# A change to a kernel

A Trainium2 kernel in Tile for eight cores. Each change is traced through the code before it is run; then its result is given, and at the end why.

## The inputs

From the reference program:

~~~python
D_MODEL = 2048
BATCH = 1
SEQ = 256
DEPTH = 1
D_MIX = D_MODEL
HEAD_DIM = 128
N_Q_HEADS = 8
N_KV_HEADS = 2
GROUP = N_Q_HEADS // N_KV_HEADS
ATTN_W = N_Q_HEADS * HEAD_DIM
LRU_W = D_MIX - ATTN_W
LRU_BLOCKS = 8
LRU_BW = LRU_W // LRU_BLOCKS
LRU_C = 8.0
CONV_W = 4
CONV_LEFT = 2
D_FF = 5632
PLE_DIM = 256
GRID_W = 64
ROPE_THETA = 10000.0
AXIS_DIM = HEAD_DIM // 2
Q_BLOCK = 128
EPS = 1e-6
IN_COLS = ATTN_W + 2 * N_KV_HEADS * HEAD_DIM + 2 * LRU_W
kernel_name = "hymba_style_bidir_attn_rglru_macaron_layer"
~~~

The reference program's inputs, by name, type and shape, before any split over the cores:

~~~text
x: bfloat16 [1, 256, 2048]
p: bfloat16 [1, 1, 256, 256]
norm_ffn1: bfloat16 [1, 2048]
w1_ffn1: bfloat16 [1, 2048, 5632]
w3_ffn1: bfloat16 [1, 2048, 5632]
w2_ffn1: bfloat16 [1, 5632, 2048]
norm_mix: bfloat16 [1, 2048]
w_in: bfloat16 [1, 2048, 3584]
q_norm: bfloat16 [1, 128]
k_norm: bfloat16 [1, 128]
conv_w: bfloat16 [1, 4, 1024]
conv_b: bfloat16 [1, 1024]
lru_wa: bfloat16 [1, 2, 8, 128, 128]
lru_ba: bfloat16 [1, 2, 8, 128]
lru_wi: bfloat16 [1, 2, 8, 128, 128]
lru_bi: bfloat16 [1, 2, 8, 128]
lru_lambda: bfloat16 [1, 2, 1024]
w_out: bfloat16 [1, 2048, 2048]
norm_ffn2: bfloat16 [1, 2048]
w1_ffn2: bfloat16 [1, 2048, 5632]
w3_ffn2: bfloat16 [1, 2048, 5632]
w2_ffn2: bfloat16 [1, 5632, 2048]
norm_ple: bfloat16 [1, 2048]
w_ple_gate: bfloat16 [1, 2048, 2048]
w_ple_proj: bfloat16 [1, 256, 2048]
norm_final: bfloat16 [2048]
~~~

## The kernel

This version passes the check below. Parts that the changes do not touch are left out, as marked.

~~~python
import math
import numpy as np
import concourse.bass as bass
from concourse import mybir
BF = mybir.dt.bfloat16
F16 = mybir.dt.float16
F32 = mybir.dt.float32
F32R = mybir.dt.float32r
AF = mybir.ActivationFunctionType
OP = mybir.AluOpType
AX = mybir.AxisListType
A8 = ("core_a", "core_b", "hbm")
EPS = 1e-6
S = 2.0 ** -7
SM = 2.0 ** -4
RC = math.sqrt(2048.0)
def input_shard_spec():
    col = (None, None, A8)
    return {
        "w1_ffn1": col, "w3_ffn1": col, "w2_ffn1": (None, A8, None),
        "w1_ffn2": col, "w3_ffn2": col, "w2_ffn2": col,
        "w_out": col, "w_ple_gate": col, "w_ple_proj": col,
# ... lines 23 to 29 left out
def _rope_tables():
    tok = np.arange(256)
    inv = (10000.0 ** (-np.arange(0, 64, 2, dtype=np.float32) / 64)).astype(np.float32)
    ang = np.concatenate([(tok // 64)[:, None].astype(np.float32) * inv, (tok % 64)[:, None].astype(np.float32) * inv], axis=1)
    c, s = np.cos(ang).astype(np.float32), np.sin(ang).astype(np.float32)
    cc = np.repeat(c, 2, axis=1)
    ss = np.stack([-s, s], axis=-1).reshape(256, 128)
    tab = np.stack([cc, ss], axis=1).reshape(2, 128, 2, 128).transpose(1, 0, 2, 3)
    return np.ascontiguousarray(tab).astype(np.float16)
XC = [(0, 2), (2, 2), (4, 2), (6, 2), (8, 2), (10, 2), (12, 2), (14, 2)]
def kernel(tc, ins, outs):
    nc = tc.nc
    out = outs[0]
    ins = {k: (v if isinstance(v, bass.AP) else v[tuple(slice(None) for _ in v.shape)]) for k, v in ins.items()}
    V, A, P, T = nc.vector, nc.scalar, nc.gpsimd, nc.tensor
    def dve(out_, a, s1, op0, s2=None, op1=None):
        if op1 is None:
            return V.tensor_scalar(out_, a, s1, None, op0)
        return V.tensor_scalar(out_, a, s1, s2, op0, op1)
    dep = mybir.DependencyInfo(mybir.DependencyClass.Sync, mybir.DependencyReason.DATA)
    def after(a, b):
        tc.add_manual_dep(a.ins, b.ins.name, dep, reason="pace")
    queue = []
    def ld(dst, src, pace=None, hold=None):
        d = nc.sync.dma_start(out=dst, in_=src)
        if pace and len(queue) >= pace:
            after(d, queue[-pace])
        if hold is not None:
            after(d, hold)
        queue.append(d)
        return d
    from contextlib import ExitStack
    with ExitStack() as es:
# ... lines 63 to 66 left out
        fp = es.enter_context(tc.sbuf_pool(name="fp", bufs=10))
        pp = es.enter_context(tc.psum_pool(name="pp", bufs=8))
        es.enter_context(tc.manual_schedule(engines={mybir.EngineType.PE, mybir.EngineType.SP, mybir.EngineType.Pool}))
        def ps(shape=(128, 512), dt=F32):
            return pp.tile(list(shape), dt, name="ps", tag="ps")
        def sb(name, shape, dt=F32, tag=None):
            return ap.tile(list(shape), dt, name=name, tag=tag or name)
# ... lines 74 to 76 left out
        xo = sb("xo", (128, 2, 256), BF)
        ld(xo[:], ins["x"][0].rearrange("(t p) d -> p t d", p=128))
        idb = sb("idb", (128, 128), BF)
        P.memset(idb[:], 0.0)
        P.affine_select(out=idb[:], in_=idb[:], compare_op=OP.not_equal, fill=1.0, base=0, pattern=[[-1, 128]], channel_multiplier=1)
        vr0 = sb("vr0", (2, 128), BF)
        nc.scalar.dma_start(out=vr0[:], in_=ins["norm_ffn1"].rearrange("o (k p) -> (o k) p", p=128))
        def load_half(n, half, c, pace=None, hold=None, hold1=None):
            w1, w3 = ins[f"w1_ffn{n}"][0], ins[f"w3_ffn{n}"][0]
            lo, hi = (0, 384) if half == 0 else (384, 704)
            k0, nk = XC[c] if half == 0 else (4 * c, 4)
            W = hi - lo
            t = wp.tile([128, nk, 2, W], BF, name=f"wu{n}{half}{c}", tag=f"wu{half}{c}")
            for m, w in enumerate((w1, w3)):
                i, r0 = k0 // 8, k0 % 8
                src = w.rearrange("(r i p) f -> p i r f", i=2, p=128)[:, i, r0:r0 + nk, lo:hi]
                ld(t[:, :, m, :], src, pace, hold if m == 0 else hold1)
            return t
        wu1a = [load_half(1, 0, 0)]
        win = ins["w_in"][0].rearrange("(r i p) f -> p i r f", i=2, p=128)
        wi = sb("wi", (128, 2, 8, 448), BF)
        ones = sb("ones", (128, 128))
# ... lines 99 to 105 left out
        idr = sb("idr", (128, 128), F32R)
        A.copy(idr[:], idb[:])
        idh = sb("idh", (128, 128), F16)
        A.copy(idh[:], idb[:])
        up = sb("up", (128, 260), F16)
        V.memset(up[:, 0:2], 0.0)
        V.memset(up[:, 258:260], 0.0)
        g8 = [list(range(8))]
        G = [sb(f"G{b}", (128, 8, 256), F16) for b in range(6)]
        X1 = [[sb(f"X1{i}{t}", (128, 8, 128), F16) for t in range(2)] for i in range(2)]
        FO = [sb(f"FO{t}", (128, 8, 128)) for t in range(2)]
        S4 = [sb(f"S4{t}", (128, 8, 1)) for t in range(2)]
        MM = [[t[:].bitcast(F16)[:, 0:4, :].rearrange("p a f -> p (a f)").rearrange("p (r f) -> p r f", f=128) for t in tt] for tt in (FO, (G[0], G[2]))]
# ... lines 119 to 122 left out
        SS = [sb(f"SS{i}", (128, 8, 2)) for i in range(3)] + [sb(f"SS3{t}", (128, 8, 1)) for t in range(2)]
        KV = sb("KV", (128, 8, 64), F16)
        KM = sb("KM", (128, 8, 64), F16)
        shared = [t[:] for t in (*G, *X1[0], *X1[1], *SS, *FO, *S4, KV, KM)]
        with tc.collective(replica_groups=g8, shared_outs=shared, sems=40) as cc:
            semn = [0]
            def bcast(dst, src, **kw):
                s_ = cc.sems[semn[0]]
                semn[0] += 1
                kw = kw or dict(repeat="R p f -> S p R f")
                inc = cc.remote_dma_broadcast_einops(dst, src, remote_sem=s_, **kw)
                tr = cc.last_trigger
                cc.wait_inc(s_, inc, acquire=[dst])
                return tr
            def rstd(ss_ap, name, n):
                rs = sb(f"rs{name}", (128, n), F32R if len(name) == 1 else F32)
                P.tensor_tensor(rs[:], ss_ap, mhalf[:, 0:n], OP.pow)
                return rs
            def rbcast(rs, name, mul=1.0):
                pr_ = ps()
                for t in range(2):
                    T.matmul(pr_[:, t * 128:(t + 1) * 128], lhsT=rs[:, t:t + 1].to_broadcast([128, 128]), rhs=idr[:], start=True, stop=True, skip_group_check=True)
                R = sb(f"R{name}", (128, 256), F32, "R1" if name == "1" else "R0")
                A.activation(R[:], pr_[:, 0:256], AF.Identity, scale=RC * mul)
                return R
            def act(psa, psb, R, g, np_=128, dup=False):
                a1 = fp.tile([128, 256], F32, name="a1", tag="f")
                V.tensor_tensor(a1[0:np_], psa, R[0:np_], OP.mult)
                th = fp.tile([128, 256], F32, name="th", tag="f")
                A.activation(th[0:np_], a1[0:np_], AF.Tanh, scale=0.5)
                br = fp.tile([128, 256], F32, name="br", tag="f")
                V.scalar_tensor_tensor(br[0:np_], psb, 0.5 * S, R[0:np_], OP.mult, OP.mult)
                s1 = fp.tile([128, 256], F32, name="s1", tag="f")
                V.scalar_tensor_tensor(s1[0:np_], th[0:np_], 1.0, a1[0:np_], OP.add, OP.mult)
                op = V.tensor_tensor(g[0:np_], s1[0:np_], br[0:np_], OP.mult)
                if dup:
                    op = V.tensor_tensor(g[64:128], s1[0:np_], br[0:np_], OP.mult)
                return op
            def up1(pa, w, k0, ks, hk, tt=(0, 1)):
                for t in tt:
                    for k in ks:
                        for j in range(3):
                            for m in range(2):
                                T.matmul(pa[j][:, m * 256 + t * 128:m * 256 + (t + 1) * 128], lhsT=w[:, k - k0, m, j * 128:(j + 1) * 128], rhs=hk[k][t],
                                         start=(k == 0 and m == 0 and t == 0), stop=(k == 15), skip_group_check=True)
            def upA(pa, wu, c, hk, tt=(0, 1)):
                k0, nk = XC[c]
                up1(pa, wu[c], k0, range(k0, k0 + nk), hk, tt)
            def up2(pb, w, k, j, hk):
                for m in range(2):
                    for t in range(2):
                        T.matmul(pb[:, m * 256 + t * 128:m * 256 + (t + 1) * 128], lhsT=w[:, k % 4, m, j * 128:(j + 1) * 128], rhs=hk[k][t],
                                 start=(k == 0 and m == 0 and t == 0), stop=(k == 15), skip_group_check=True)
            def pack(wb, c):
                w_ = wp.tile([128, 4, 2, 64], BF, name="wt", tag=f"wt{c}")
                P.tensor_copy(w_[:], wb[c][:, :, :, 256:320])
                return w_
            def up3(pt, wt, c, hk):
                for k in range(4 * c, 4 * c + 4):
                    for t in range(2):
                        T.matmul(pt[:, t * 128:(t + 1) * 128], lhsT=wt[:, k % 4].rearrange("p m f -> p (m f)"), rhs=hk[k][t], start=(k == 0 and t == 0), stop=(k == 15), skip_group_check=True)
            lasttr = [None]
            lastsm = [None]
            def resid(i, tt, pd, xprev, xprevg, xnew, mul, gmul, dst, dt, pst):
                t0, n = tt[0], len(tt)
                tk = slice(t0 * 128, (t0 + n) * 128)
                m = qp.tile([128, n, 128], dt, name="xm", tag="xm")
                mf = m[:].rearrange("p t f -> p (t f)")
                lasttr[0] = V.scalar_tensor_tensor(mf, pd, gmul[:, i:i + 1], xprevg[:, i, tk], OP.mult, OP.add)
                for t in range(n):
                    bcast(dst[i][t0 + t], m[:, t, :])
                V.scalar_tensor_tensor(xnew[:, i, tk], pd, mul, xprev[:, i, tk], OP.mult, OP.add)
                sq = qp.tile([128, 256], BF, name="sq", tag="sq")
                A.activation(sq[:, 0:n * 128], xnew[:, i, tk], AF.Square)
                def fin():
                    for t in range(n):
                        o_, st = pst(t0 + t)
                        T.matmul(o_, lhsT=sq[:, t * 128:(t + 1) * 128], rhs=onesb[:], start=(i == 0 and st), stop=(i == 1), skip_group_check=True)
                return fin
            def pair(pss):
                return lambda t: (pss[:, t:t + 1], t == 0)
            def share(sm, ssd, nm):
                bcast(ssd[:], sm[:])
                sst = sb(f"sst{nm}", (128, 2))
                V.tensor_reduce(sst[:], ssd[:].rearrange("p r t -> p t r"), AX.X, OP.add)
                return sst
            def stat(pss, ssd, nm):
                sm = sb(f"sm{nm}", (128, 2))
                lastsm[0] = dve(sm[:], pss[:, 0:2], 256 * EPS, OP.add)
                return share(sm, ssd, nm)
            def warm(n):
                pw = ps()
                for _ in range(n):
                    T.matmul(pw[:, 0:256], lhsT=wrm[:, 0:128], rhs=wrm[:, 0:256], start=True, stop=True, skip_group_check=True)
# ... lines 217 to 224 left out
            def xsend(i):
                for t in range(2):
                    tp_ = T.transpose(px[:, i, t, :], xo[:, t, i * 128:(i + 1) * 128], idb[:])
                m = tp.tile([128, 2, 128], F16, name="xm", tag="xm")
                for t in range(2):
                    xop[0] = dve(m[:, t, :], px[:, i, t, :], vf[:, i:i + 1], OP.mult)
                    if i == 0 and t == 1:
                        xop.append(xop[0])
                    bcast(X1[i][t], m[:, t, :])
                return tp_
# ... lines 235 to 238 left out
            for t in range(2):
                jk = qp.tile([128, 256], BF, name="jk", tag="sq")
# ... lines 241 to 248 left out
            for b in range(5):
                t = wp.tile([128, 2048], BF, name=f"wd1{b}", tag=f"wd{b}")
                ld(t[:], ins["w2_ffn1"][0, b * 128:(b + 1) * 128])
                wd1.append(t)
            t = wp.tile([128, 2048], BF, name="wd15", tag="wd5")
# ... lines 254 to 263 left out
            def vec(src, n):
                r = nrow[0]
                nc.gpsimd.dma_start(out=vr[r:r + n, :], in_=src)
                nrow[0] += n
                return r
# ... lines 269 to 276 left out
            NV = nrow[0]
# ... lines 278 to 308 left out
            def ld_in(i, n_, pace=None, hold=None, rr=slice(0, 8)):
                lo, n, off = offs[n_]
                ld(wi[:, i, rr, lo:lo + n], win[:, i, rr, bass.ds(off, n)], pace, hold)
            def ld_kv(i, pace, hold=None):
                for g in range(2):
                    ld(wi[:, i, :, 128 + 32 * g:160 + 32 * g], win[:, i, :, bass.ds(koff + 128 * g, 32)], pace, hold)
# ... lines 315 to 320 left out
            def ld_wo(c, pace=None, hold=None):
                ld(wo[:, c * 4:(c + 1) * 4, :], ins["w_out"][0, c * 512:(c + 1) * 512].rearrange("(k p) d -> p k d", p=128), pace, hold)
# ... lines 323 to 345 left out
            cp = sb("cp", (128, 2))
# ... lines 347 to 353 left out
            def rsum(i, tt):
                psm = ps()
                n = len(tt) * 128
                PR = PR0 if i == 0 else PR1[tt[0]]
                for r in range(8):
                    T.matmul(psm[:, 0:n], lhsT=idh[:], rhs=PR[:, r, :], start=(r == 0), stop=(r == 7), skip_group_check=True)
                if not pss1:
                    pss1.append(ps())
                return resid(i, tt, psm[:, 0:n], xT, xTg, x1, 0.5 / S, gm[:, 0, :], X1, F16, pair(pss1[0]))
            trs_ = []
            pd = [ps() for _ in range(4)]
            def dmm(o_, st, b, d, tk):
                T.matmul(o_, lhsT=wd1[b][:, d * 128:(d + 1) * 128], rhs=g1[b][:, tk], start=(b == 0 and st), stop=(b == 5), skip_group_check=True)
# ... lines 367 to 379 left out
            for t in range(2):
# ... lines 381 to 393 left out
                if t == 0:
                    ld_kv(1, None, lastev)
                    ld(lw[:, 0], ins["lru_wa"][0, :, 0].rearrange("d i j -> i d j"))
                    ld(lw[:, 1], ins["lru_wi"][0, :, 0].rearrange("d i j -> i d j"))
                    fin0 = rsum(0, (0, 1))
            ld_in(1, 1, None, lastev)
            TC = sb("TC", (128, 2, 2, 128))
            TS = sb("TS", (128, 2, 2, 128))
            for t in range(2):
                for m in range(2):
                    after(V.tensor_tensor(TC[:, t, m, :], tabs[:, t, 0, :], gq[:, m, :], OP.mult), lastev)
                    gsw = gq[:, m, :].rearrange("p (a b) -> p a b", b=2)[:, :, ::-1]
                    after(V.tensor_tensor(TS[:, t, m, :].rearrange("p (a b) -> p a b", b=2), tabs[:, t, 1, :].rearrange("p (a b) -> p a b", b=2), gsw, OP.mult), lastev)
            pq, pu, py, pkv = ps(), ps(), ps(), ps((128, 2, 64))
            def proj(i, what, rr=range(8), tt=(0, 1)):
                for t in tt:
                    for r in rr:
                        kw = dict(start=(i == 0 and r == 0 and t == 0), stop=(i == 1 and r == 7), skip_group_check=True)
                        xt, tk = X1[i][t][:, r, :], slice(t * 128, (t + 1) * 128)
                        if what == "u":
                            T.matmul(pu[:, tk], lhsT=wi[:, i, r, 192:320], rhs=xt, **kw)
                        elif what == "y":
                            T.matmul(py[:, tk], lhsT=wi[:, i, r, 320:448], rhs=xt, **kw)
                        elif what == "q":
                            T.matmul(pq[:, t * 256:t * 256 + 128], lhsT=xt, rhs=wi[:, i, r, 0:128], **kw)
                        else:
                            T.matmul(pkv[:, t, :], lhsT=xt, rhs=wi[:, i, r, 128:192], **kw)
            proj(0, "q")
            proj(0, "kv")
            proj(0, "u", tt=(0,))
            fin1b = rsum(1, (1,))
            proj(0, "u", tt=(1,))
            ld_in(0, 2, None, lasttr[0], slice(0, 4))
            fin0()
            fin1a()
            proj(1, "kv", tt=(0,))
            proj(1, "q", tt=(0,))
            fin1b()
            es2 = ExitStack()
            es2.enter_context(tc.manual_schedule(engines={mybir.EngineType.Activation, mybir.EngineType.DVE}))
            pqv = pq[:].rearrange("p (t f) -> p t f", t=2)
            KVt = KV[:].rearrange("p r (t f) -> p t r f", t=2)
            ssq = sb("ssq", (128, 4))
            def sums(m, src):
                for t in range(2):
                    jk2 = tp.tile([128, 128], BF, name="jk2", tag="jk2")
                    j_ = jk2[:] if m == 0 else jk2[:].rearrange("p (a b) -> p a b", b=32)
                    A.activation(j_, src(t), AF.Square, accum_out=ssq[:, m * 2 + t:m * 2 + t + 1])
            mq = [sb(f"mq{m}", (128, 2)) for m in range(2)]
            rq = [sb(f"rq{m}", (128, 2)) for m in range(2)]
            def rmsq(m):
                V.scalar_tensor_tensor(mq[m][:], ssq[:, 2 * m:2 * m + 2], 1.0 if m == 0 else 1.0 / 128, em[:, m, :], OP.mult, OP.add)
            def un(v):
                return v.rearrange("p t (a b) -> p t a b", b=2)
            def sw(v):
                return un(v)[:, :, :, ::-1]
            sst1 = stat(pss1[0], SS[1], "1")
            rs1 = rstd(sst1[:], "1", 2)
            proj(1, "u", tt=(0,))
            proj(1, "kv", tt=(1,))
            proj(1, "u", tt=(1,))
            for g in range(2):
                src = pkv[:, :, 32 * g:32 + 32 * g].unsqueeze(1).to_broadcast([128, 4, 2, 32])
                cKM = (A.copy if g else V.tensor_copy)(KM[:, 4 * g:4 * g + 4, :].rearrange("p s (t f) -> p s t f", t=2), src)
            proj(1, "q", tt=(1,))
            R1 = rbcast(rs1, "1", 1.0 / S)
            bcast(KV[:], KM[:], rearrange="R p S f -> S p R f")
            ld_in(0, 2, None, cKM, slice(4, 8))
            ld_in(1, 2)
            for c in range(4):
                ld_wo(c)
            wu2a = [load_half(2, 0, c, 6) for c in range(3)]
            gf0 = sb("gf0", (128, 256), BF)
            ld(gf0[:], ins["norm_final"].unsqueeze(0).to_broadcast([128, 256]))
            pin = sb("pin", (128, 2, 256), BF)
            ld(pin[:], ins["p"][0, 0].rearrange("(t p) d -> p t d", p=128))
            wpp = sb("wpp", (128, 2, 256), BF)
            ld(wpp[:], ins["w_ple_proj"][0].rearrange("(k p) d -> p k d", p=128))
            em = sb("em", (128, 2, 2))
            dve(em[:, 0, :], sst1[:], 128 * EPS * S * S / 2048, OP.mult)
            dve(em[:, 1, :], sst1[:], EPS * S * S / 2048, OP.mult)
            rv = sb("rv", (128, 2))
            dve(rv[:], rs1[:].bitcast(F32), SM * RC / S, OP.mult)
            t1 = sb("t1", (128, 2, 128), F32, "tabs")
            t2 = sb("t2", (128, 2, 2, 128))
            qr0 = sb("qr0", (128, 2, 128), F16)
            qr1 = sb("qr1", (128, 2, 128), F16)
            sums(0, lambda t: pqv[:, t, 0:128])
            V.tensor_tensor(up[:, 2:258], pu[:, 0:256], R1[:], OP.mult)
            puc = ps()
            for j in range(4):
                T.matmul(puc[:, 0:256], lhsT=dcw[:, j, :], rhs=up[:, j:j + 256], start=(j == 0), stop=(j == 3), skip_group_check=True)
            proj(0, "y", range(4))
            V.tensor_tensor(t1[:], pqv[:, :, 0:128], TC[:, :, 0, :], OP.mult)
            rmsq(0)
            t1k = sb("t1k", (128, 2, 128))
            P.tensor_tensor(t1k[:].rearrange("p t (r f) -> p t r f", f=32), KVt[:, :, 0:4, :], TC[:, :, 1, :].rearrange("p t (r f) -> p t r f", f=32), OP.mult)
            sums(1, lambda t: KVt[:, t, 0:4, :])
            for t in range(2):
                kp = KVt[:, t, 0:4, :].rearrange("p r (a b) -> p r a b", b=2)[:, :, :, ::-1]
                V.tensor_tensor(t2[:, 1, t].rearrange("p (r a b) -> p r a b", r=4, b=2), kp, TS[:, t, 1, :].rearrange("p (r a b) -> p r a b", r=4, b=2), OP.mult)
            V.tensor_tensor(un(t2[:, 0]), sw(pqv[:, :, 0:128]), un(TS[:, :, 0, :]), OP.mult)
            rmsq(1)
            V.tensor_tensor(qr1[:], t1k[:], t2[:, 1], OP.add)
            V.tensor_tensor(qr0[:], t1[:], t2[:, 0], OP.add)
            for m in (0, 1):
                P.tensor_tensor(rq[m][:], mq[m][:], mhalf[:, 0:2], OP.pow)
            es_, rnk = rq
            uh = sb("uh", (128, 256), F16)
            A.activation(uh[:], puc[:, 0:256], AF.Identity, bias=vv[:, r_cb:r_cb + 1])
            ptq, ptk = ps((128, 256), F16), ps()
            trs = sb("trs", (128, 2, 2, 256), F32)
            at = sb("at", (128, 2, 256), F32)
            tz = sb("tz", (128, 2, 256), F32)
            a2 = sb("a2", (128, 2, 256), F32)
            pz = [ps(), ps()]
            for m in range(2):
                for d in range(2):
                    T.matmul(pz[m][:, d * 256:(d + 1) * 256], lhsT=lw[:, m, d, :], rhs=uh[:], start=True, stop=True, skip_group_check=True)
            proj(0, "y", range(4, 8))
            for t in range(2):
                T.transpose(ptq[:, t * 128:(t + 1) * 128], qr0[:, t, :], idh[:])
            for m in range(2):
                for d in range(2):
                    A.activation(trs[:, m, d], pz[m][:, d * 256:(d + 1) * 256], AF.Tanh, bias=hb[:, 2 * m + d:2 * m + d + 1], scale=0.5)
            wz = sb("wz", (128, 2, 256), F32, "xT")
            dve(wz[:, 0], trs[:, 0, 0], cp[:, 0:1], OP.mult, cp[:, 0:1], OP.add)
            P.tensor_scalar(wz[:, 1], trs[:, 0, 1], cp[:, 1:2], cp[:, 1:2], OP.mult, OP.add)
            A.activation(at[:], wz[:], AF.Exp)
            A.activation(tz[:], wz[:], AF.Tanh, scale=-1.0)
            dgk = sb("dgk", (128, 2, 128), F16)
            for t in range(2):
                dve(dgk[:, t, :], idh[:], rnk[:, t:t + 1], OP.mult)
            proj(1, "y", tt=(0,))
            for t in range(2):
                T.matmul(ptk[:, t * 128:(t + 1) * 128], lhsT=qr1[:, t, :], rhs=dgk[:, t, :], start=True, stop=True, skip_group_check=True)
            qT = sb("qT", (128, 256), F16)
            V.tensor_copy(qT[:], ptq[:])
            kT = sb("kT", (128, 256), F16)
            V.tensor_copy(kT[:], ptk[:, 0:256])
            vs = sb("vs", (128, 2, 128), F16)
            for t in range(2):
                P.tensor_scalar(vs[:, t, :].rearrange("p (r f) -> p r f", f=32), KVt[:, t, 4:8, :], rv[:, t:t + 1], None, OP.mult)
            sqa = sb("sqa", (128, 2, 256), F32, "xTg")
            for d in range(2):
                P.tensor_tensor(sqa[:, d], at[:, d], at[:, d], OP.mult)
            proj(1, "y", tt=(1,))
            psc = [ps(), ps()]
            for t in range(2):
                T.matmul(psc[t][:, 0:256], lhsT=qT[:, t * 128:(t + 1) * 128], rhs=kT[:], start=True, stop=True, skip_group_check=True)
            warm(8)
            c0 = math.sqrt(2.0 / math.pi)
            yy = fp.tile([128, 256], F32, name="yy", tag="f")
            V.tensor_tensor(yy[:], py[:, 0:256], R1[:], OP.mult)
            mx = sb("mx", (128, 2))
            nm = sb("nm", (128, 2))
            V.tensor_reduce(mx[:, 0:1], psc[0][:, 0:256], AX.X, OP.max)
            V.scalar_tensor_tensor(nm[:, 0:1], mx[:, 0:1], -1.0, es_[:, 0:1], OP.mult, OP.mult)
            V.tensor_reduce(mx[:, 1:2], psc[1][:, 0:256], AX.X, OP.max)
            V.scalar_tensor_tensor(nm[:, 1:2], mx[:, 1:2], -1.0, es_[:, 1:2], OP.mult, OP.mult)
            pe = [sb(f"pe{t}", (128, 256), F16) for t in range(2)]
            sme = [sb(f"sme{t}", (128, 1)) for t in range(2)]
            for t in range(2):
                A.activation(pe[t][:], psc[t][:, 0:256], AF.Exp, bias=nm[:, t:t + 1], scale=es_[:, t:t + 1], accum_out=sme[t][:])
            yt = fp.tile([128, 256], F32, name="yt", tag="f")
            V.scalar_tensor_tensor(yt[:], yy[:], 0.044715 * c0, yy[:], OP.mult, OP.mult)
            yi = fp.tile([128, 256], F32, name="yi", tag="f")
            V.scalar_tensor_tensor(yi[:], yt[:], c0, yy[:], OP.add, OP.mult)
            ty = fp.tile([128, 256], F32, name="ty", tag="f")
            A.activation(ty[:], yi[:], AF.Tanh)
            mmt = [sb(f"mm{d}", (128, 256)) for d in range(2)]
            iu = [fp.tile([128, 256], F32, name=f"iu{d}", tag="f") for d in range(2)]
            ppT = [ps(), ps()]
            prT = [sb(f"prT{t}", (128, 2, 128), F16) for t in range(2)]
            gy = fp.tile([128, 256], F32, name="gy", tag="f")
            bx = [fp.tile([128, 256], F32, name=f"bx{d}", tag="f") for d in range(2)]
            P.tensor_tensor(iu[1][:], trs[:, 1, 1], uh[:], OP.mult)
            P.tensor_tensor(iu[1][:], iu[1][:], uh[:], OP.add)
            ma = [sb(f"ma{t}", (128, 128), F16) for t in range(2)]
            pav = [ps((128, 128)), ps((128, 128))]
            for t in range(2):
                ri = sb(f"ri{t}", (128, 1))
                V.reciprocal(ri[:], sme[t][:])
                dgr = sb(f"dgr{t}", (128, 128), F16)
                dve(dgr[:], idh[:], ri[:], OP.mult)
                for s_ in range(2):
                    T.matmul(ppT[t][:, s_ * 128:(s_ + 1) * 128], lhsT=pe[t][:, s_ * 128:(s_ + 1) * 128], rhs=dgr[:], start=True, stop=True, skip_group_check=True)
                warm(2)
                if t == 0:
                    for d in range(2):
                        V.scalar_tensor_tensor(a2[:, d], sqa[:, d], 1.0, tz[:, d], OP.add, OP.mult)
                        A.activation(mmt[d][:], a2[:, d], AF.Sqrt)
            def av(t):
                for s_ in range(2):
                    T.matmul(pav[t][:], lhsT=vs[:, s_, :], rhs=prT[t][:, s_, :], start=(s_ == 0), stop=(s_ == 1), skip_group_check=True)
            V.tensor_copy(prT[0][:].rearrange("p s f -> p (s f)"), ppT[0][:, 0:256])
            av(0)
            V.scalar_tensor_tensor(iu[0][:], trs[:, 1, 0], 1.0, uh[:], OP.add, OP.mult)
            V.tensor_copy(prT[1][:].rearrange("p s f -> p (s f)"), ppT[1][:, 0:256])
            warm(2)
            av(1)
            maop = [V.tensor_copy(ma[0][:], pav[0][:])]
            V.scalar_tensor_tensor(gy[:], ty[:], 1.0, yy[:], OP.add, OP.mult)
            maop.append(A.copy(ma[1][:], pav[1][:]))
            for t in range(2):
                bcast(MM[0][t], ma[t][:])
            wu2a.append(load_half(2, 0, 3, None, maop[0], maop[1]))
            hh = [fp.tile([128, 256], F32, name=f"hh{d}", tag="f") for d in range(2)]
            for d in range(2):
                V.tensor_tensor(bx[d][:], iu[d][:], mmt[d][:], OP.mult)
            V.tensor_tensor_scan(hh[0][:], at[:, 0], bx[0][:], 0.0, OP.mult, OP.add)
            V.tensor_tensor_scan(hh[1][:, ::-1], at[:, 1, ::-1], bx[1][:, ::-1], 0.0, OP.mult, OP.add)
            ml = [sb(f"ml{t}", (128, 128), F16) for t in range(2)]
            mlop = []
            for t in range(2):
                tk = slice(t * 128, (t + 1) * 128)
                hsum = fp.tile([128, 128], F32, name="hsum", tag="f")
                V.tensor_tensor(hsum[:], hh[0][:, tk], hh[1][:, tk], OP.add)
                mlop.append(V.scalar_tensor_tensor(ml[t][:], hsum[:], 0.25 * SM, gy[:, tk], OP.mult, OP.mult))
                bcast(MM[1][t], ml[t][:])
            wu2a.append(load_half(2, 0, 4, None, mlop[0], mlop[1]))
            x1g = sb("x1g", (128, 2, 256))
            for i in range(2):
                A.activation(x1g[:, i, :], x1[:, i, :], AF.Identity, scale=vv[:, r_f2 + i:r_f2 + i + 1])
            gf = sb("gf", (128, 256), F32, "R1")
            A.activation(gf[:], gf0[:], AF.Identity, scale=RC)
            es2.close()
            warm(10)
            po = [[ps((128, 128)) for t in range(2)] for i in range(2)]
            for n, t, i in ((n, t, i) for n in range(2) for t in range(2) for i in range(2)):
                for r in range(8):
                    T.matmul(po[i][t][:], lhsT=wo[:, n * 8 + r, i * 128:(i + 1) * 128], rhs=MM[n][t][:, r, :],
                             start=(n == 0 and r == 0), stop=(n == 1 and r == 7), skip_group_check=True)
            x2 = sb("x2r", (128, 2, 256), F32, "xT")
            pss2 = ps()
            fins = []
            for t in range(2):
                for i in range(2):
                    fins.append(resid(i, (t,), po[i][t][:], x1, x1g, x2, 1.0 / SM, gm[:, 1, :], X2, BF, pair(pss2)))
            wu2a += [load_half(2, 0, c, 4, lasttr[0] if c == 5 else None) for c in (5, 6, 7)]
            wu2b = [load_half(2, 1, c, 4) for c in range(4)]
            wd2 = [wp.tile([128, 8, 256], BF, name=f"wd2{b}", tag=f"wd{b}") for b in range(5)] + [wp.tile([128, 4, 256], BF, name="wd25", tag="wd5")]
            wr = ins["w2_ffn2"][0].rearrange("(r f) d -> f r d", r=8)
            wtl = ins["w2_ffn2"][0].rearrange("(a two f) d -> two f a d", two=2, f=704)
            def ld_wd2(b, pace=None, hold=None):
                if b < 5:
                    return ld(wd2[b][:], wr[b * 128:(b + 1) * 128], pace, hold)
                for h_ in range(2):
                    ld(wd2[5][h_ * 64:(h_ + 1) * 64], wtl[h_, 640:704], pace, hold if h_ == 0 else None)
            for b in (0, 1):
                ld_wd2(b, 4)
            hk2 = [[X2[i][t][:, r, :] for t in range(2)] for i in range(2) for r in range(8)]
            gd = [t[:].bitcast(BF) for t in G]
            pa = [ps() for _ in range(3)]
            for t in range(2):
                for c in range(3):
                    upA(pa, wu2a, c, hk2, (t,))
            for f in fins:
                f()
            pre = tp.tile([128, 1], F32, name="pre", tag="s4")
            A.activation(pre[:], mhalf[:, 0:1], AF.Tanh)
            sst2 = stat(pss2, SS[2], "2")
            rs2 = rstd(sst2[:], "2", 2)
            for c in range(3, 8):
                upA(pa, wu2a, c, hk2)
                if c == 5:
                    R2 = rbcast(rs2, "2")
            wt2 = [pack(wu2b, c) for c in range(4)]
            x2g = sb("x2g", (128, 2, 256), F32, "x1g")
            for i in range(2):
                A.activation(x2g[:, i, :], x2[:, i, :], AF.Identity, scale=vple[:, i:i + 1])
            def gsend(psa, psb, b, np_=128):
                g = sb(f"g2{b}", (128, 256), BF, f"g1{b}")
                op = act(psa, psb, R2, g[:], np_, np_ < 128)
                bcast(gd[b], g[:])
                return op
            for j in range(3):
                gop = gsend(pa[j][:, 0:256], pa[j][:, 256:512], j)
                if j != 1:
                    ld_wd2(2 if j == 0 else 5, None, gop)
            wg = sb("wg", (128, 2, 8, 256), BF, "wi")
            wgr = ins["w_ple_gate"][0].rearrange("(r i p) d -> p i r d", i=2, p=128)
            pt = ps()
            for c in range(4):
# ... lines 678 to 687 left out
            for j in range(2):
                ld(wg[:, j], wgr[:, j])
            for r in range(0, 8, 2):
                V.tensor_copy(gd[5][64:128, r, :], gd[5][64:128, r + 1, :])
# ... lines 692 to 694 left out
            for k in range(2):
                for t in range(2):
                    T.transpose(ppt[:, k, t, :], pin[:, t, k * 128:(k + 1) * 128], idb[:])
            V.tensor_copy(pT[:], ppt[:].rearrange("p i t f -> p i (t f)"))
            pss3 = [ps(), ps()]
            def pst3(t):
                return pss3[t][:, 0:1], True
            def down2(o_, i, tk, bb):
                for b in bb:
                    if b == 5:
                        for a in range(4):
                            T.matmul(o_, lhsT=wd2[5][:, a, i * 128:(i + 1) * 128], rhs=gd[5][:, 2 * a, tk], start=False, stop=False, skip_group_check=True)
                        continue
                    for r in range(8):
                        T.matmul(o_, lhsT=wd2[b][:, r, i * 128:(i + 1) * 128], rhs=gd[b][:, r, tk], start=(b == 0 and r == 0), stop=(b == 4 and r == 7), skip_group_check=True)
            def res3(i, tt, o_):
                return resid(i, tt, o_, x2, x2g, x3, 0.5 / S, gm[:, 2, :], X3, BF, pst3)
            es3 = ExitStack()
            es3.enter_context(tc.manual_schedule(engines={mybir.EngineType.Activation, mybir.EngineType.DVE}))
            hpp = sb("hpp", (128, 2, 256), F32, "tabs")
            def ple():
                for t in range(2):
                    ppl = ps()
                    for k in range(2):
                        T.matmul(ppl[:, 0:256], lhsT=pT[:, k, t * 128:(t + 1) * 128], rhs=wpp[:, k, :], start=(k == 0), stop=(k == 1))
                    dve(hpp[:, t, :], ppl[:, 0:256], 0.5, OP.mult)
            pd = ps()
            pd0 = ps((128, 128))
# ... lines 723 to 731 left out
            def xadd(t, fin):
                fin()
                sm = sb(f"sm3{t}", (128, 1))
                dve(sm[:], pss3[t][:, 0:1], 256 * EPS, OP.add)
                bcast(SS[3 + t][:], sm[:])
                px3 = ps()
                for i in range(2):
                    T.transpose(px3[:, i * 128:(i + 1) * 128], x3[:, i, t * 128:(t + 1) * 128], idr[:].bitcast(F32))
                V.tensor_tensor(xpp[:, t, :], px3[:, 0:256], hpp[:, t, :], OP.add)
            def xstat(t):
                sst = sb(f"sst3{t}", (128, 1))
                V.tensor_reduce(sst[:], SS[3 + t][:].rearrange("p r o -> p (r o)"), AX.X, OP.add)
                rh.append(rstd(sst[:], f"3{t}", 1))
            pd1 = ps((128, 128))
            down2(pd1[:], 1, slice(128, 256), (0, 1, 2, 5))
# ... lines 747 to 752 left out
            def gate(i, t):
                for r in range(8):
                    T.matmul(pgt[t][:, 0:256], lhsT=X3[i][t][:, r, :], rhs=wg[:, i, r, :],
                             start=(i == 0 and r == 0), stop=(i == 1 and r == 7), skip_group_check=True)
# ... lines 757 to 764 left out
            for t in range(2):
                tg = fp.tile([128, 256], F32, name="tg", tag="f")
                A.activation(tg[:], pgt[t][:, 0:256], AF.Tanh, scale=rh[t][:, 0:1])
                x4 = fp.tile([128, 256], F32, name="x4", tag="f")
                V.tensor_tensor(x4[:], tg[:], hpp[:, t, :], OP.mult)
                V.tensor_tensor(x4[:], x4[:], xpp[:, t, :], OP.add)
                fm = tp.tile([128, 256], BF, name="fm", tag="fm")
                s4l = tp.tile([128, 1], F32, name="s4l", tag="s4l")
                jk3 = qp.tile([128, 256], BF, name="jk3", tag="sq")
# ... lines 774 to 777 left out
            for t in range(2):
                s4 = tp.tile([128, 1], F32, name="s4", tag="s4")
                V.tensor_reduce(s4[:], S4[t][:].rearrange("p r o -> p (r o)"), AX.X, OP.add)
                s4e = tp.tile([128, 1], F32, name="s4e", tag="s4e")
# ... lines 782 to 784 left out
                F = FO[t][:].bitcast(BF)
# ... lines 786 to 790 left out
~~~

## The check

Each version is built for the chip and then run in the instruction-level simulator with its race detector on. The run must end, and the outputs must be finite and agree with the reference within bounds. A version can fail by a data race, a semaphore race, a deadlock, NaN or inf, wrong values, a read of memory that it has not written, or a refusal by the build. The simulator fills memory that was never written with NaN and refuses most reads of bytes that still belong to an earlier tile. Tile gives a tile its slot at its first write; tiles of one tag take their slots in the order in which the code first writes them, while other ready work may be reordered; a deadlock over slots is found when the kernel is built.

## Change 1, to the kernel above

~~~diff
--- before.py
+++ after.py
@@ -138,10 +138,13 @@
                 rs = sb(f"rs{name}", (128, n), F32R if len(name) == 1 else F32)
                 P.tensor_tensor(rs[:], ss_ap, mhalf[:, 0:n], OP.pow)
                 return rs
-            def rbcast(rs, name, mul=1.0):
+            def rbps(rs):
                 pr_ = ps()
                 for t in range(2):
                     T.matmul(pr_[:, t * 128:(t + 1) * 128], lhsT=rs[:, t:t + 1].to_broadcast([128, 128]), rhs=idr[:], start=True, stop=True, skip_group_check=True)
+                return pr_
+            def rbcast(rs, name, mul=1.0, pr_=None):
+                pr_ = pr_ or rbps(rs)
                 R = sb(f"R{name}", (128, 256), F32, "R1" if name == "1" else "R0")
                 A.activation(R[:], pr_[:, 0:256], AF.Identity, scale=RC * mul)
                 return R
@@ -456,19 +459,15 @@
                 src = pkv[:, :, 32 * g:32 + 32 * g].unsqueeze(1).to_broadcast([128, 4, 2, 32])
                 cKM = (A.copy if g else V.tensor_copy)(KM[:, 4 * g:4 * g + 4, :].rearrange("p s (t f) -> p s t f", t=2), src)
             proj(1, "q", tt=(1,))
-            R1 = rbcast(rs1, "1", 1.0 / S)
+            warm(3)
+            pR1 = rbps(rs1)
+            warm(7)
             bcast(KV[:], KM[:], rearrange="R p S f -> S p R f")
             ld_in(0, 2, None, cKM, slice(4, 8))
             ld_in(1, 2)
             for c in range(4):
                 ld_wo(c)
-            wu2a = [load_half(2, 0, c, 6) for c in range(3)]
-            gf0 = sb("gf0", (128, 256), BF)
-            ld(gf0[:], ins["norm_final"].unsqueeze(0).to_broadcast([128, 256]))
-            pin = sb("pin", (128, 2, 256), BF)
-            ld(pin[:], ins["p"][0, 0].rearrange("(t p) d -> p t d", p=128))
-            wpp = sb("wpp", (128, 2, 256), BF)
-            ld(wpp[:], ins["w_ple_proj"][0].rearrange("(k p) d -> p k d", p=128))
+            wu2a = [load_half(2, 0, c, 6) for c in range(2)]
             em = sb("em", (128, 2, 2))
             dve(em[:, 0, :], sst1[:], 128 * EPS * S * S / 2048, OP.mult)
             dve(em[:, 1, :], sst1[:], EPS * S * S / 2048, OP.mult)
@@ -478,25 +477,28 @@
             t2 = sb("t2", (128, 2, 2, 128))
             qr0 = sb("qr0", (128, 2, 128), F16)
             qr1 = sb("qr1", (128, 2, 128), F16)
+            pus = fp.tile([128, 256], F32, name="pus", tag="f")
+            V.tensor_copy(pus[:], pu[:, 0:256])
             sums(0, lambda t: pqv[:, t, 0:128])
-            V.tensor_tensor(up[:, 2:258], pu[:, 0:256], R1[:], OP.mult)
+            R1 = rbcast(None, "1", 1.0 / S, pR1)
+            V.tensor_tensor(t1[:], pqv[:, :, 0:128], TC[:, :, 0, :], OP.mult)
+            V.tensor_tensor(un(t2[:, 0]), sw(pqv[:, :, 0:128]), un(TS[:, :, 0, :]), OP.mult)
+            V.scalar_tensor_tensor(up[:, 2:258], pR1[:, 0:256], RC / S, pus[:], OP.mult, OP.mult)
             puc = ps()
             for j in range(4):
                 T.matmul(puc[:, 0:256], lhsT=dcw[:, j, :], rhs=up[:, j:j + 256], start=(j == 0), stop=(j == 3), skip_group_check=True)
             proj(0, "y", range(4))
-            V.tensor_tensor(t1[:], pqv[:, :, 0:128], TC[:, :, 0, :], OP.mult)
-            rmsq(0)
             t1k = sb("t1k", (128, 2, 128))
             P.tensor_tensor(t1k[:].rearrange("p t (r f) -> p t r f", f=32), KVt[:, :, 0:4, :], TC[:, :, 1, :].rearrange("p t (r f) -> p t r f", f=32), OP.mult)
             sums(1, lambda t: KVt[:, t, 0:4, :])
+            rmsq(0)
             for t in range(2):
                 kp = KVt[:, t, 0:4, :].rearrange("p r (a b) -> p r a b", b=2)[:, :, :, ::-1]
                 V.tensor_tensor(t2[:, 1, t].rearrange("p (r a b) -> p r a b", r=4, b=2), kp, TS[:, t, 1, :].rearrange("p (r a b) -> p r a b", r=4, b=2), OP.mult)
-            V.tensor_tensor(un(t2[:, 0]), sw(pqv[:, :, 0:128]), un(TS[:, :, 0, :]), OP.mult)
+            V.tensor_tensor(qr0[:], t1[:], t2[:, 0], OP.add)
             rmsq(1)
             V.tensor_tensor(qr1[:], t1k[:], t2[:, 1], OP.add)
-            V.tensor_tensor(qr0[:], t1[:], t2[:, 0], OP.add)
-            for m in (0, 1):
+            for m in (1, 0):
                 P.tensor_tensor(rq[m][:], mq[m][:], mhalf[:, 0:2], OP.pow)
             es_, rnk = rq
             uh = sb("uh", (128, 256), F16)
@@ -517,18 +519,17 @@
                 for d in range(2):
                     A.activation(trs[:, m, d], pz[m][:, d * 256:(d + 1) * 256], AF.Tanh, bias=hb[:, 2 * m + d:2 * m + d + 1], scale=0.5)
             wz = sb("wz", (128, 2, 256), F32, "xT")
-            dve(wz[:, 0], trs[:, 0, 0], cp[:, 0:1], OP.mult, cp[:, 0:1], OP.add)
             P.tensor_scalar(wz[:, 1], trs[:, 0, 1], cp[:, 1:2], cp[:, 1:2], OP.mult, OP.add)
             A.activation(at[:], wz[:], AF.Exp)
             A.activation(tz[:], wz[:], AF.Tanh, scale=-1.0)
-            dgk = sb("dgk", (128, 2, 128), F16)
-            for t in range(2):
-                dve(dgk[:, t, :], idh[:], rnk[:, t:t + 1], OP.mult)
-            proj(1, "y", tt=(0,))
-            for t in range(2):
-                T.matmul(ptk[:, t * 128:(t + 1) * 128], lhsT=qr1[:, t, :], rhs=dgk[:, t, :], start=True, stop=True, skip_group_check=True)
             qT = sb("qT", (128, 256), F16)
             V.tensor_copy(qT[:], ptq[:])
+            dgk = sb("dgk", (128, 2, 128), F16)
+            for t in range(2):
+                dve(dgk[:, t, :], idh[:], rnk[:, t:t + 1], OP.mult)
+            for t in range(2):
+                T.matmul(ptk[:, t * 128:(t + 1) * 128], lhsT=qr1[:, t, :], rhs=dgk[:, t, :], start=True, stop=True, skip_group_check=True)
+            dve(wz[:, 0], trs[:, 0, 0], cp[:, 0:1], OP.mult, cp[:, 0:1], OP.add)
             kT = sb("kT", (128, 256), F16)
             V.tensor_copy(kT[:], ptk[:, 0:256])
             vs = sb("vs", (128, 2, 128), F16)
@@ -537,14 +538,13 @@
             sqa = sb("sqa", (128, 2, 256), F32, "xTg")
             for d in range(2):
                 P.tensor_tensor(sqa[:, d], at[:, d], at[:, d], OP.mult)
+            proj(1, "y", tt=(0,))
+            psc = [ps(), ps()]
+            for t in range(2):
+                T.matmul(psc[t][:, 0:256], lhsT=qT[:, t * 128:(t + 1) * 128], rhs=kT[:], start=True, stop=True, skip_group_check=True)
             proj(1, "y", tt=(1,))
-            psc = [ps(), ps()]
-            for t in range(2):
-                T.matmul(psc[t][:, 0:256], lhsT=qT[:, t * 128:(t + 1) * 128], rhs=kT[:], start=True, stop=True, skip_group_check=True)
-            warm(8)
+            warm(12)
             c0 = math.sqrt(2.0 / math.pi)
-            yy = fp.tile([128, 256], F32, name="yy", tag="f")
-            V.tensor_tensor(yy[:], py[:, 0:256], R1[:], OP.mult)
             mx = sb("mx", (128, 2))
             nm = sb("nm", (128, 2))
             V.tensor_reduce(mx[:, 0:1], psc[0][:, 0:256], AX.X, OP.max)
@@ -555,6 +555,8 @@
             sme = [sb(f"sme{t}", (128, 1)) for t in range(2)]
             for t in range(2):
                 A.activation(pe[t][:], psc[t][:, 0:256], AF.Exp, bias=nm[:, t:t + 1], scale=es_[:, t:t + 1], accum_out=sme[t][:])
+            yy = fp.tile([128, 256], F32, name="yy", tag="f")
+            V.tensor_tensor(yy[:], py[:, 0:256], R1[:], OP.mult)
             yt = fp.tile([128, 256], F32, name="yt", tag="f")
             V.scalar_tensor_tensor(yt[:], yy[:], 0.044715 * c0, yy[:], OP.mult, OP.mult)
             yi = fp.tile([128, 256], F32, name="yi", tag="f")
@@ -567,8 +569,11 @@
             prT = [sb(f"prT{t}", (128, 2, 128), F16) for t in range(2)]
             gy = fp.tile([128, 256], F32, name="gy", tag="f")
             bx = [fp.tile([128, 256], F32, name=f"bx{d}", tag="f") for d in range(2)]
-            P.tensor_tensor(iu[1][:], trs[:, 1, 1], uh[:], OP.mult)
-            P.tensor_tensor(iu[1][:], iu[1][:], uh[:], OP.add)
+            for d in range(2):
+                P.tensor_tensor(iu[d][:], trs[:, 1, d], uh[:], OP.mult)
+                P.tensor_tensor(iu[d][:], iu[d][:], uh[:], OP.add)
+            P.tensor_tensor(gy[:], ty[:], yy[:], OP.mult)
+            P.tensor_tensor(gy[:], gy[:], yy[:], OP.add)
             ma = [sb(f"ma{t}", (128, 128), F16) for t in range(2)]
             pav = [ps((128, 128)), ps((128, 128))]
             for t in range(2):
@@ -588,16 +593,14 @@
                     T.matmul(pav[t][:], lhsT=vs[:, s_, :], rhs=prT[t][:, s_, :], start=(s_ == 0), stop=(s_ == 1), skip_group_check=True)
             V.tensor_copy(prT[0][:].rearrange("p s f -> p (s f)"), ppT[0][:, 0:256])
             av(0)
-            V.scalar_tensor_tensor(iu[0][:], trs[:, 1, 0], 1.0, uh[:], OP.add, OP.mult)
             V.tensor_copy(prT[1][:].rearrange("p s f -> p (s f)"), ppT[1][:, 0:256])
             warm(2)
             av(1)
-            maop = [V.tensor_copy(ma[0][:], pav[0][:])]
-            V.scalar_tensor_tensor(gy[:], ty[:], 1.0, yy[:], OP.add, OP.mult)
+            maop = [A.copy(ma[0][:], pav[0][:])]
             maop.append(A.copy(ma[1][:], pav[1][:]))
             for t in range(2):
                 bcast(MM[0][t], ma[t][:])
-            wu2a.append(load_half(2, 0, 3, None, maop[0], maop[1]))
+            wu2a.append(load_half(2, 0, 2, None, maop[0], maop[1]))
             hh = [fp.tile([128, 256], F32, name=f"hh{d}", tag="f") for d in range(2)]
             for d in range(2):
                 V.tensor_tensor(bx[d][:], iu[d][:], mmt[d][:], OP.mult)
@@ -611,12 +614,10 @@
                 V.tensor_tensor(hsum[:], hh[0][:, tk], hh[1][:, tk], OP.add)
                 mlop.append(V.scalar_tensor_tensor(ml[t][:], hsum[:], 0.25 * SM, gy[:, tk], OP.mult, OP.mult))
                 bcast(MM[1][t], ml[t][:])
-            wu2a.append(load_half(2, 0, 4, None, mlop[0], mlop[1]))
+            wu2a.append(load_half(2, 0, 3, None, mlop[0], mlop[1]))
             x1g = sb("x1g", (128, 2, 256))
             for i in range(2):
                 A.activation(x1g[:, i, :], x1[:, i, :], AF.Identity, scale=vv[:, r_f2 + i:r_f2 + i + 1])
-            gf = sb("gf", (128, 256), F32, "R1")
-            A.activation(gf[:], gf0[:], AF.Identity, scale=RC)
             es2.close()
             warm(10)
             po = [[ps((128, 128)) for t in range(2)] for i in range(2)]
@@ -630,7 +631,7 @@
             for t in range(2):
                 for i in range(2):
                     fins.append(resid(i, (t,), po[i][t][:], x1, x1g, x2, 1.0 / SM, gm[:, 1, :], X2, BF, pair(pss2)))
-            wu2a += [load_half(2, 0, c, 4, lasttr[0] if c == 5 else None) for c in (5, 6, 7)]
+            wu2a += [load_half(2, 0, c, 4, lasttr[0] if c == 4 else None) for c in (4, 5, 6, 7)]
             wu2b = [load_half(2, 1, c, 4) for c in range(4)]
             wd2 = [wp.tile([128, 8, 256], BF, name=f"wd2{b}", tag=f"wd{b}") for b in range(5)] + [wp.tile([128, 4, 256], BF, name="wd25", tag="wd5")]
             wr = ins["w2_ffn2"][0].rearrange("(r f) d -> f r d", r=8)
@@ -640,6 +641,12 @@
                     return ld(wd2[b][:], wr[b * 128:(b + 1) * 128], pace, hold)
                 for h_ in range(2):
                     ld(wd2[5][h_ * 64:(h_ + 1) * 64], wtl[h_, 640:704], pace, hold if h_ == 0 else None)
+            gf0 = sb("gf0", (128, 256), BF)
+            ld(gf0[:], ins["norm_final"].unsqueeze(0).to_broadcast([128, 256]))
+            pin = sb("pin", (128, 2, 256), BF)
+            ld(pin[:], ins["p"][0, 0].rearrange("(t p) d -> p t d", p=128))
+            wpp = sb("wpp", (128, 2, 256), BF)
+            ld(wpp[:], ins["w_ple_proj"][0].rearrange("(k p) d -> p k d", p=128))
             for b in (0, 1):
                 ld_wd2(b, 4)
             hk2 = [[X2[i][t][:, r, :] for t in range(2)] for i in range(2) for r in range(8)]
@@ -709,6 +716,8 @@
                         T.matmul(o_, lhsT=wd2[b][:, r, i * 128:(i + 1) * 128], rhs=gd[b][:, r, tk], start=(b == 0 and r == 0), stop=(b == 4 and r == 7), skip_group_check=True)
             def res3(i, tt, o_):
                 return resid(i, tt, o_, x2, x2g, x3, 0.5 / S, gm[:, 2, :], X3, BF, pst3)
+            gf = sb("gf", (128, 256), F32, "R1")
+            A.activation(gf[:], gf0[:], AF.Identity, scale=RC)
             es3 = ExitStack()
             es3.enter_context(tc.manual_schedule(engines={mybir.EngineType.Activation, mybir.EngineType.DVE}))
             hpp = sb("hpp", (128, 2, 256), F32, "tabs")
~~~

### Trace

1. The hunks in order:
   - `rbcast` is split into `rbps` (PSUM tag "ps") and a scaling part with a new argument `pr_`.
   - The R1 call becomes `warm(3)`, `pR1 = rbps(rs1)`, `warm(7)`; `load_half(2, 0, c, 6)` drops from 3 trips to 2; the loads of `gf0`, `pin` and `wpp` move away.
   - New `pus` (tag "f") copies `pu`; `up` is formed from `pR1` and `pus`; `t1`, `t2[:, 0]`, `rmsq(0)` and `qr0` are reordered; the pow loop runs (1, 0).
   - `dve(wz[:, 0], ...)` moves below the ptk matmuls; `qT`, `dgk` and the ptk matmuls are reordered.
   - `proj(1, "y")` is split around psc; `warm(8)` becomes `warm(12)`; `yy` moves below the `pe` exps.
   - `iu[0]` and `gy` go to Pool; `maop[0]` goes to ScalarE.
   - Weight loads shift: c = 2 after `ma`, 3 after `ml`, 4..7 later.
   - `gf0`, `pin` and `wpp` load before the `wd2` loads; `gf` (tag "R1") is made just before `es3`.

2. Does the split of `rbcast` keep the value? Old: R1 = (RC/S)·pr. New: the same activation over `pR1[:, 0:256]`, with `RC * mul` and mul = 1/S. `rs` is None on this call, but `pr_ or rbps(rs)` reaches `rbps` only if the tile tests false, and no printed line defines a truth test for a tile. The call for R2 passes no `pr_`, so it goes through `rbps(rs2)` as before.

3. Is the new `up` operand legal? `V.scalar_tensor_tensor(up[:, 2:258], pR1[:, 0:256], RC / S, pus[:], OP.mult, OP.mult)` has one PSUM tensor input and one SBUF input. The Trainium skill's PSUM page says a VectorE instruction may take at most one tensor input from PSUM, with a second read as zeros; copying `pu` into `pus` respects that. The output is fp16 in SBUF, and the product is pr·(RC/S)·pu, equal to the old one. ScalarE and VectorE both read `pR1`; these are accesses within one tile's bank, which Tile serializes.

4. Can PSUM slots run out? In PE order the first writes are pw, pR1, pw, puc, py, pz0, pz1, ptq, ptk, psc0, psc1. At puc the live set is at most pq, pu, pkv, pss1, two pw, pR1 and puc, which is 8. Of these pss1 was read by `stat` before rs1 existed, and pu and pR1 are both read before `up` lets puc start. At ptk the possible holders are puc, py, pz0, pz1, ptq and ptk, with pq read earlier on DVE. psc needs `qT` and `kT`, so ptq and ptk have been read. The holding of py until the moved `yy` adds one bank beside psc0, psc1, pw and ppT0: five. No circular wait appears.

5. Tag "f", ten slots: pus, yy, yt, yi, ty, iu0, iu1, gy, bx0, bx1 fill ten; hh0 follows pus, whose reader is `up`, and hh1 can follow yt, whose last reader is `yi`. Both readers precede the scans without depending on them. That closes.

6. Order of the wz lines. Before the change the code has `dve(wz[:, 0], ...)`, then `P.tensor_scalar(wz[:, 1], ...)`, then `A.activation(at[:], wz[:], AF.Exp)`. After it:
   - `wz = sb("wz", (128, 2, 256), F32, "xT")`
   - `P.tensor_scalar(wz[:, 1], trs[:, 0, 1], ...)`
   - `A.activation(at[:], wz[:], AF.Exp)`
   - `A.activation(tz[:], wz[:], AF.Tanh, scale=-1.0)`
   - `qT`, `dgk`, two ptk matmuls
   - `dve(wz[:, 0], trs[:, 0, 0], cp[:, 0:1], OP.mult, cp[:, 0:1], OP.add)`

   Who writes `wz[:, 0]` before the Exp? The tile is 512 fp32 per partition: columns 0..255 belong to d = 0, 256..511 to d = 1. The Pool write covers only 256..511. The Exp reads all of 0..511.

7. Could the scheduler move the DVE write ahead of the Exp? Dependencies follow the order in which the code traces accesses. Exp has a read-after-write edge to the Pool write alone, while the later DVE write gets a write-after-read edge to Exp and Tanh. So the DVE write is forced after both. ScalarE and DVE are also under `tc.manual_schedule` here, between the `es2` entry and `es2.close()`. The fault holds on every schedule.

8. What lies in those bytes? Tag "xT" was used by the earlier `xT`, read in `resid` through `xprev`. The new tile gets its slot at the Pool write, which covers only half. Columns 0..255 of the new tile have no write of their own; at best they hold the old tile's finite data, at worst unwritten fill. The check refuses most reads of bytes that still belong to an earlier tile. Values going on to `at[:, 0]`, `sqa` and the forward scan would otherwise be wrong, but the read comes first. The allocation of `xT` is left out; either content gives the same kind of failure.

9. Does anything earlier fail? `t1`, `t2[:, 0]` and `qr0` read `TC`, `TS` and `pq`, all written earlier. `rmsq(0)` follows `em` and `sums(0)`. `rq[1]` before `rq[0]` on Pool needs only `mq`, produced on DVE without reading `rq`. All execute without a missing writer.

10. Remaining places. `wu2a` is appended in the order 0, 1, 2, 3, 4..7, so `wu[c]` matches `XC[c]`. The hold for c = 4 uses the `lasttr` of the attention residual, set just above. `gf0`, `pin` and `wpp` are loaded before `gf`, the transposes and `ple`; `gf` takes tag "R1" after `yy`, the last printed reader of R1. The Pool `gy` computes ty·yy + yy, equal to (ty+1)·yy; `iu[0]` likewise.

11. Forecast: the first and certain fault is the ScalarE Exp reading `wz[:, 0]` before its only writer, in a slot inherited through tag "xT". The simulator should refuse it as a read of another tile's or unwritten bytes. Wrong values or NaN would come only if that read were let through; the PSUM and pool questions closed.

Verdict before the run: it reads memory that it has not written, or goes out of bounds (chance of passing: 2 in 100).

### Result

The version read memory that it had not written, or went out of bounds.

~~~text
concourse.bass_interp.WorkerFailure: Worker process crashed during simulation: 1 (exit code 1), 2 (exit code 1), 3 (exit code 1), 4 (exit code 1), 5 (exit code 1), 6 (exit code 1), 7 (exit code 1), 8 (exit code 1)
Worker 1 raised RuntimeError: Attempt to read data for sbuf tensor wz_1225 (id: 157) accessed memory that's potentially conflicting with
- xT_473 (line 73, id: 66)
(The other workers' errors are in this exception's `raised`, and on stderr.)
~~~

## Trying a fix

Steps 6 to 8 found this fault. The message's `wz_1225` (id 157) is the tile the Exp reads; `xT_473` (line 73, id 66) is the earlier tag "xT" tile still owning columns 0..255. Exp and Tanh must follow the moved `wz[:, 0]` write, which preserves the new DVE order.

~~~diff
--- before.py
+++ after.py
@@ -521,6 +521,4 @@
             wz = sb("wz", (128, 2, 256), F32, "xT")
             P.tensor_scalar(wz[:, 1], trs[:, 0, 1], cp[:, 1:2], cp[:, 1:2], OP.mult, OP.add)
-            A.activation(at[:], wz[:], AF.Exp)
-            A.activation(tz[:], wz[:], AF.Tanh, scale=-1.0)
             qT = sb("qT", (128, 256), F16)
             V.tensor_copy(qT[:], ptq[:])
@@ -531,4 +529,6 @@
                 T.matmul(ptk[:, t * 128:(t + 1) * 128], lhsT=qr1[:, t, :], rhs=dgk[:, t, :], start=True, stop=True, skip_group_check=True)
             dve(wz[:, 0], trs[:, 0, 0], cp[:, 0:1], OP.mult, cp[:, 0:1], OP.add)
+            A.activation(at[:], wz[:], AF.Exp)
+            A.activation(tz[:], wz[:], AF.Tanh, scale=-1.0)
             kT = sb("kT", (128, 256), F16)
             V.tensor_copy(kT[:], ptk[:, 0:256])
~~~

Both halves of `wz` are now written before `A.activation(at[:], wz[:], AF.Exp)`, so both activations gain edges to the DVE and Pool writers. ScalarE keeps its order, since only DVE and PE lines were crossed; `sqa` still follows `at`. No tile or bank is added, and `dgk` does not need `at`, so no cycle forms. A hidden slot or synchronization fault in the large reordering is the remaining risk, judged small. Chance of passing: 87 in 100.

The patched version passed the check.

The pass confirms the cure: both halves of `wz` are written before Exp and Tanh read them; the patched version was not run on a chip. The two activations now also wait for the `qT` and `dgk` writes ahead of `dve(wz[:, 0], ...)` in DVE order, giving up that overlap. Putting that write back above Exp would also mend it, but undo that move. Of the forecast's edges, only the DVE one is new.

## Why change 1 failed

The deciding rule is the check's own: most reads of bytes that still belong to an earlier tile are refused, this read of `wz` among them. Before the change, the `wz[:, 0]` write stood before the Exp and protected it. That the Exp is the refused reader is likely, as the first reader in code order; the message does not name the instruction.

A chip does not refuse the read (not run). The order in the code still makes the Exp consume leftover `xT` values, so `at[:, 0]`, `sqa` and the forward scan would be wrong.

The trace in hindsight. The forecast was right. Steps 6 and 7 decided it: the half-tile count and the order of the DVE write after its readers. Step 8 left "old tile's finite data" or "unwritten fill" open, because the allocation of `xT` stands in left-out lines; the message settles it as `xT`. The patched version's pass bears out both deciding steps.

Step 4 rightly leaves `py` out of the live set at puc: `pq, pu, py, pkv = ps(), ps(), ps(), ps((128, 2, 64))` only creates it, and its first write is `proj(0, "y", range(4))`, after puc.

To carry over. When a write to one part of a tile is moved past other instructions, check that every read of the whole tile still comes after the writes of all its parts, above all where the tile reuses an earlier tile's tag.
